# A change to a kernel

A Trainium2 kernel in raw Bass. Each change is traced through the code before it is run; then its result is given, and at the end why.

## The inputs

From the reference program:

~~~python
D_MODEL = 1024
BATCH = 1
SEQ = 1024
DEPTH = 1
DEC_BATCH = 8
DEC_SEQ = 1
PAST_LEN = 4096
PAGE_SIZE = 128
D_CONV = 512
CONV_W = 3
N_HEADS = 8
Q_LORA = 384
KV_LORA = 256
NOPE_DIM = 64
ROPE_DIM = 32
V_DIM = 64
QK_DIM = NOPE_DIM + ROPE_DIM
ROPE_BASE = 10000.0
ATTN_SCALE = QK_DIM ** -0.5
Q_BLOCK = 128
N_GROUPS = 4
EXP_PER_GROUP = 8
N_EXPERTS = N_GROUPS * EXP_PER_GROUP
TOP_K = 2
D_EXPERT = 512
MOE_BLOCK = 128
DN_ALPHA = (2 * DEPTH) ** 0.25
DN_BETA = (8 * DEPTH) ** -0.25
LN_EPS = 1e-5
RMS_EPS = 1e-6
_IN_SPLITS = (D_CONV, 2 * D_CONV, 3 * D_CONV, 3 * D_CONV + Q_LORA,
              3 * D_CONV + Q_LORA + KV_LORA, 3 * D_CONV + Q_LORA + KV_LORA + ROPE_DIM,
              3 * D_CONV + Q_LORA + KV_LORA + ROPE_DIM + D_MODEL)
IN_COLS = 3 * D_CONV + Q_LORA + KV_LORA + ROPE_DIM + 2 * D_MODEL
kernel_name = 'hybrid_conv_mla_hmoe_step'
~~~

The reference program's inputs, by name, type and shape:

~~~text
x_prompt: float32 [1, 1024, 1024]
x_sample: float32 [8, 1, 1024]
cache_ckv: float32 [1, 320, 128, 256]
cache_krope: float32 [1, 320, 128, 32]
state_conv: float32 [1, 8, 2, 512]
page_table: int32 [8, 32]
w_in: float32 [1, 1024, 4256]
conv_w: float32 [1, 3, 512]
q_norm_g: float32 [1, 384]
w_uq: float32 [1, 384, 768]
kv_norm_g: float32 [1, 256]
w_uk: float32 [1, 256, 8, 64]
w_uv: float32 [1, 256, 8, 64]
w_br_conv: float32 [1, 512, 1024]
w_br_attn: float32 [1, 512, 1024]
w_o: float32 [1, 1024, 1024]
ln1_g: float32 [1, 1024]
ln1_b: float32 [1, 1024]
router_w_group: float32 [1, 1024, 4]
router_b_group: float32 [1, 4]
router_w_expert: float32 [1, 1024, 32]
router_b_expert: float32 [1, 32]
w_gate: float32 [1, 32, 1024, 512]
w_up: float32 [1, 32, 1024, 512]
w_down: float32 [1, 32, 512, 1024]
ln2_g: float32 [1, 1024]
ln2_b: float32 [1, 1024]
~~~

## The kernel

This version passes the check below. Parts that the changes do not touch are left out, as marked.

~~~python
from contextlib import ExitStack
import numpy as np
import concourse.bass as bass
from concourse import mybir
F32 = mybir.dt.float32
I32 = mybir.dt.int32
U32 = mybir.dt.uint32
ALU = mybir.AluOpType
ACT = mybir.ActivationFunctionType
AX_X = mybir.AxisListType.X
ds = bass.ds
P = 128
D = 1024
SEQ = 1024
NS = 8
T = SEQ + NS
NT = SEQ // P + 1
KD = D // P
DC = 512
NH = 8
QL_ = 384
CL = 256
NOPE, ROPE, VD = 64, 32, 64
# ... lines 24 to 28 left out
NLD = NPG // RT
# ... lines 30 to 32 left out
NE = NG * EG
FE = 512
ALPHA = 2.0 ** 0.25
LN_EPS, RMS_EPS = 1e-5, 1e-6
NOVER = (2 * T - 1) // P
NBLK = NE + NOVER
# ... lines 39 to 50 left out
        self.eng, self.sem, self.base, self.n = eng, sem, 0, 0
    def link(self, ins):
        self.n += 1
        ins.then_inc(self.sem, 1)
        self.eng.wait_ge(self.sem, self.base + self.n)
# ... lines 56 to 61 left out
def build(nc, a):
    ctx = ExitStack()
    with ctx:
        def sem(name):
            return ctx.enter_context(nc.semaphore(name))
        arena = ctx.enter_context(nc.sbuf_tensor("arena", [P, 53200], F32))
        psum = ctx.enter_context(nc.psum_tensor("psum", [P, 8, 512], F32))
        ctx.enter_context(nc.allow_non_contiguous_dma(reason="small vectors laid out over partitions"))
        def at(off, *shape):
            n = int(np.prod(shape))
            v = arena[:, off:off + n]
            if len(shape) == 2:
                v = v.rearrange("p (a b) -> p a b", b=shape[1])
            if len(shape) == 3:
                v = v.rearrange("p (a b c) -> p a b c", b=shape[1], c=shape[2])
            return v
        class Zone:
            def __init__(self, lo, hi):
                self.o, self.hi = lo, hi
            def __call__(self, *shape):
                v = at(self.o, *shape)
                self.o += int(np.prod(shape))
                assert self.o <= self.hi, (self.o, self.hi)
                return v
        Z0, Z1, Z2, Z3, Z4, END = 0, 9216, 17472, 25664, 50240, 53200
# ... lines 87 to 155 left out
        mT = at(Z1, KD, T)
        wo_sb = at(Z2, KD, D)
        z = Zone(HALF_W, Z4)
        xr = z(3, D)
        ln_t = z(2, D)
        ln1g, ln1b = z(D), z(D)
        hT = z(2, KD, P)
# ... lines 163 to 170 stand in the diff
        act_t = z(FE)
        hid = z(2, FE)
# ... lines 173 to 182 stand in the diff
        fin = h_sb
        ln2g, ln2b = at(oh_at, D), at(oh_at + D, D)
        z = Zone(Z4, END)
        ident = z(P)
# ... lines 187 to 226 left out
        wts, p_sum = z(2, NT), z(NT)
        d_f, slot_of = z(2, NT), z(2, NT)
        tok_i, tok_f = z(NT), z(NT)
# ... lines 230 to 235 stand in the diff
        x_ld = [sem(f"x_ld{i}") for i in range(3)]
        xt_done = sem("xt_done")
        xt_act, xt_dve = sem("xt_act"), sem("xt_dve")
# ... lines 239 to 255 left out
        wgate_ld = [sem(f"wgate_ld{i}") for i in range(4)]
# ... lines 257 to 285 left out
        ln1_ld = sem("ln1_ld")
        wo_done, r_dve, var_dve, sd_act = sem("wo_done"), sem("r_dve"), sem("var_dve"), sem("sd_act")
        h_dve, h_out = sem("h_dve"), sem("h_out")
# ... lines 289 to 295 stand in the diff
        th_done, th_act, d_done, y_act, y_dve = sem("th_done"), sem("th_act"), sem("d_done"), sem("y_act"), sem("y_dve")
        rows_out, sums_whole = sem("rows_out"), sem("sums_whole")
        xg_clear = sem("xg_clear")
        ow_ld, ox_ld, ov_out = sem("ow_ld"), sem("ox_ld"), sem("ov_out")
        wt_rdy, ws_done, ws_dve = sem("wt_rdy"), sem("ws_done"), sem("ws_dve")
# ... lines 301 to 304 left out
        ah_act, ah_out = sem("ah_act"), [sem("ah_out0"), sem("ah_out1")]
        gates = nc.dram_tensor("gates", (KD, 2, P, T), F32).ap()
        h_rows = nc.dram_tensor("h_rows", (T, D), F32).ap()
        rec_rows = nc.dram_tensor("rec_rows", (NH * (SEQ // P), P), F32).ap()
        sums = nc.dram_tensor("sums", (T + P, D), F32).ap()
        block = ctx.enter_context(nc.Block())
        NQ = SEQ // P
        FB = 2
        def fill_ps(rows=P, lo=0):
# ... lines 314 to 323 left out
            return 3 * hh + b + (6 + 18 * (p - 1) + 11 if p else 0)
        def fills_before(i, k):
            return (PRE if i or k >= 0 else 0) + sum(map(sum, PAIR_FILLS[:i])) + sum(PAIR_FILLS[i][:max(k, 0)])
# ... lines 327 to 332 stand in the diff
        def slot_of_fill(m):
            n = m - PRE_FILLS
            if n < 0:
                return (-1, 0)
            b, n = divmod(n, sum(FILLS))
# ... lines 338 to 348 left out
        def bset(s, rows=P, lo=0):
            return psum[lo:lo + rows, 3 * s:3 * s + 3, 0:SP3]
        @block.sync
        def _(sp):
# ... lines 353 to 382 left out
            def load_gate(p, s):
                col = (C_GC, C_GA)[s % 2] + (2 * p + s // 2) * P
                sp.dma_start(wring[:, s, :, :], w_in[:, :, col:col + P]).then_inc(wgate_ld[s], 16)
# ... lines 386 to 423 left out
            for hh in range(2):
                one = rec_rows.rearrange("(c h i) q -> h c (i q)", h=2, i=NQ)[hh]
                sp.dma_start(rec_all[VD * hh:VD * (hh + 1)], one.partition_broadcast(VD)).then_inc(rec_ld, 16)
# ... lines 427 to 432 left out
            def load_branch(j, par):
                for g, w in enumerate((w_bc, w_ba)):
                    sp.dma_start(wring[:, 2 * par + g, 0:4, :], w[:, :, ds(j * P, P)]).then_inc(wgate_ld[2 * par + g], 16)
                    sp.dma_start(gate_in[:, 2 * par + g, :], gates[ds(j, 1), g, :, :].rearrange("a p n -> (a p) n")).then_inc(gate_ld[2 * par + g], 16)
# ... lines 437 to 459 left out
            sp.dma_start(ln1b, a["ln1_b"][0].partition_broadcast(P)).then_inc(ln1_ld, 16)
            sp.dma_start(w_r[:, :, 0:NG], rw("router_w_group")).then_inc(ln1_ld, 16)
# ... lines 462 to 476 stand in the diff
                if t + 3 < NT:
                    load_residual(t + 3)
            sp.wait_ge(lg_done, NT)
# ... lines 480 to 490 stand in the diff
                with sp.Fori(0, NOVER) as o:
                    on = sp.value_load(ov_on[0:1, ds(o, 1)].bitcast(I32), min_val=0, max_val=1)
# ... lines 493 to 500 stand in the diff
                r = rows_of(t)
                sp.dma_start(fin[0:r, t, :], sums[t * P:t * P + r, :]).then_inc(f_ld[t], 16)
# ... lines 503 to 506 left out
            sp.wait_ge(h_out, 16 * NT)
# ... lines 508 to 516 left out
        def _(pool):
            pool.memset(ident, 0.0).then_inc(pool_const, 1)
# ... lines 519 to 539 left out
            pool.dma_start(pt_i.bitcast(I32), a["page_table"].rearrange("b (g q) -> q (b g)", q=RT)).then_inc(idx_i, 16)
            pool.memset(sel, 1.0).then_inc(pool_sel, 1)
            pool.iota(row_i.bitcast(I32), pattern=[[0, 1]], base=0, channel_multiplier=1).then_inc(pool_sel, 1)
            pool.wait_ge(pool_sel, 1)
            RW = P // RT
            pool.affine_select(out=sel, in_=sel, compare_op=ALU.is_ge, fill=0.0, base=0, pattern=[[1, P]], channel_multiplier=-RW).then_inc(pool_sel, 1)
            pool.wait_ge(pool_sel, 3)
            pool.affine_select(out=sel, in_=sel, compare_op=ALU.is_ge, fill=0.0, base=RW - 1, pattern=[[-1, P]], channel_multiplier=RW).then_inc(pool_sel, 1)
# ... lines 548 to 550 left out
            def load_cache(b):
                for g in range(NLD):
                    off = bass.IndirectOffsetOnAxis(ap=cache_idx[:, b * NLD + g:b * NLD + g + 1].bitcast(U32), axis=0)
                    pool.indirect_dma_start(kn[b % 2][:, g, :, :].rearrange("p r c -> p (r c)"), None, ckv_rows, off).then_inc(kn_ld[b % 2][g], 16)
                    pool.indirect_dma_start(kr_in[b % 2][:, g, :], None, kr_rows, off).then_inc(kn_ld[b % 2][g], 16)
# ... lines 556 to 569 left out
            pool.wait_ge(m_dve, KD)
            for v, c in ((m1, 0.0), (m2, 0.0), (m12, 0.0), (cum[:, 0, :], 0.0), (gx, 0.0), (lg, -3e38)):
# ... lines 572 to 601 stand in the diff
                for o in range(NOVER):
                    with pool.If(pool.value_load(ov_on[0:1, o:o + 1].bitcast(I32), min_val=0, max_val=1)):
                        if o > 0:
                            pool.wait_ge(te_done, NE + o)
                        gather_block(NE + o, 0, ox_ld)
                        pool.wait_ge(y_act, NE + o + 1)
                        add_rows(NE + o, 0, ov_out)
# ... lines 609 to 611 left out
            for t in range(NT):
                v = fin[0:rows_of(t), t, :]
                pool.wait_ge(g_dve, t + 1)
                pool.tensor_tensor(v, v, ln2b[0:rows_of(t)], ALU.add).then_inc(f_pool, 1)
        @block.tensor
        def _(pe):
            mm = nc.tensor.matmul
# ... lines 619 to 644 left out
            for n in range(NPRE):
# ... lines 646 to 658 left out
                if n == SUM_KV + 2:
                    pe.wait_ge(pool_sel, 4)
                    pe.wait_ge(idx_f, 1)
                    mm(psum[:, 7, 0:NS * NLD], sel, pt_f, start=True, stop=True).then_inc(idx_done, 1)
# ... lines 663 to 920 left out
            with pe.Fori(0, KD // 2) as i:
                for par in range(2):
                    j = 2 * i + par
                    for g, (src, free) in enumerate(((convT, yc_dve), (oT, ya_dve))):
                        pe.wait_ge(wgate_ld[2 * par + g], 16 * (NH // 2) + 16 * i + 16)
# ... lines 926 to 961 left out
            mm(psum[:, 0, 0:NT * NE], tri, every(m12), start=True, stop=False)
            mm(psum[:, 0, 0:NT * NE], ones, every(cum[:, 0:NT, :]), start=False, stop=True)
            mm(psum[:, 1, 0:NE], ones, cum[:, NT, :], start=True, stop=True).then_inc(pos_done, 1)
            for n in range(2 * NT):
                r = rows_of(n % NT)
# ... lines 967 to 988 stand in the diff
                for n in range(2 * NT):
# ... lines 990 to 1031 stand in the diff
                with pe.Fori(0, NOVER) as o:
                    on = pe.value_load(ov_on[0:1, ds(o, 1)].bitcast(I32), min_val=0, max_val=1)
                    with pe.If(on):
                        pe.wait_ge(ox_ld, 16 * o + 16)
                        pe.wait_ge(y_act, NE + o)
# ... lines 1037 to 1048 stand in the diff
                r = rows_of(t)
                act.wait_ge(xt_done, 2 * t + 1)
                nc.scalar.copy(xT[:, 0:4, t * P:t * P + r],
                               psum[:, 2 * (t % 2), :].rearrange("p (k n) -> p k n", n=P)[:, :, 0:r]).then_inc(xt_act, 1)
            for k, dsts in enumerate((((0, ckvT[:, 0, :]), (1, ckvT[:, 1, :])), ((4, cqT[:, 0, :]), (5, cqT[:, 1, :]), (6, cqT[:, 2, :])))):
                for n, dst in dsts:
                    act.wait_ge(proj_done, n + 1)
                    nc.scalar.copy(third(dst), bset(n % 2)).then_inc(setev[n % 2], 1)
                act.wait_ge(setev[1], (SUM_KV, SUM_Q)[k] // 2 + 1)
                nc.scalar.activation(rs[:, k, :], rs[:, k, :], ACT.Sqrt).then_inc(std_ready, 1)
            for t in range(NT):
                r = rows_of(t)
                if t < NQ:
                    act.wait_ge(v_done, t + 1)
                    nc.scalar.copy(v_sb[:, t, :, :], psum[:, t % 2, :].rearrange("p (h d) -> p h d", d=VD)).then_inc(v_act, 1)
# ... lines 1064 to 1066 left out
                nc.scalar.copy(nat[0:r, t % 2, :], psum[0:r, 6 + t % 2, 0:CL + ROPE]).then_inc(nat_ev, 1)
            def gates_left(p, lo, hi):
                for j in range(3 * 4):
                    if lo <= KD * j + KD - 1 < hi:
# ... lines 1071 to 1075 left out
                        nc.scalar.copy(gate_st[s % 2][:, b * SP3:(b + 1) * SP3], psum[:, GB + n % 3, 0:SP3]).then_inc(chunk_act, 1)
            def q_left(p, hh, b):
# ... lines 1078 to 1081 left out
                nc.scalar.copy(qT[:, hh, b * SP3:(b + 1) * SP3], psum[:, GB + n % 3, 0:SP3]).then_inc(chunk_act, 1)
            def k_left(p):
                act.wait_ge(k_done, p + 1)
                nc.scalar.copy(kT[0:NOPE, 0, :], scores_ps(0)[0:NOPE]).then_inc(k_act, 1)
# ... lines 1086 to 1092 left out
            def turned_left(p, i, hh):
                act.wait_ge(pt_done, 2 * (NQ * p + i) + hh + 1)
                w = min((i + 1) * P, 512)
                nc.scalar.copy(probT[:, hh, 0:w // P, :].rearrange("p k n -> p (k n)"), psum[:, 2 * hh, 0:w]).then_inc(pt_act, 1)
# ... lines 1097 to 1141 left out
            def rope_turned(b, half):
                act.wait_ge(krt_done, 2 * b + half + 1)
                nc.scalar.copy(krt_s[:, half, :], psum[:, 5, :]).then_inc(krt_act, 1)
# ... lines 1145 to 1148 left out
            def probs_left(b):
                act.wait_ge(spt_done, b + 1)
                nc.scalar.copy(s_probT[:, 0:4, :, :].rearrange("p g q h -> p (g q h)"), psum[:, 6, :]).then_inc(spt_left, 1)
# ... lines 1152 to 1180 left out
            nc.scalar.activation(c_w[0:NS], c_dif[0:NS], ACT.Exp, scale=SCALE).then_inc(small_left, 1)
            act.wait_ge(ue_done, 1)
            nc.scalar.copy(uend_nat[0:10, :], psum[0:10, 1, :]).then_inc(ue_ev, 1)
            with act.Fori(0, KD // 2) as i:
                for par in range(2):
                    for g in range(2):
                        act.wait_ge(gate_ld[2 * par + g], GATE_BASE[2 * par + g] + 16 * i + 16)
                        nc.scalar.activation(gate_in[:, 2 * par + g, :], gate_in[:, 2 * par + g, :], ACT.Sigmoid).then_inc(sg_act, 1)
            for t in range(NT):
# ... lines 1190 to 1195 left out
                for n in range(2):
                    ins = nc.scalar.copy(hT[:, t % 2, 4 * n:4 * n + 4, 0:r], psum[:, 4 + n, :].rearrange("p (k n) -> p k n", n=P)[:, :, 0:r])
                ins.then_inc(ht_act, 1)
                if t >= 2:
                    act.wait_ge(ah_out[t % 2], 16 * (t // 2))
                nc.scalar.mul(ah[0:r, t % 2, :], h_sb[0:r, t, :], ALPHA).then_inc(ah_act, 1)
                act.wait_ge(ah_act, t + 1)
# ... lines 1203 to 1245 stand in the diff
                    on = act.value_load(ov_on[0:1, ds(o, 1)].bitcast(I32), min_val=0, max_val=1)
                    with act.If(on):
                        act.wait_ge(te_done, NE + o + 1)
                        rows_turned(0, (0, 1)).then_inc(te_act, 1)
                        act.wait_ge(g_done, NE + o + 1)
                        gate_sig().then_inc(gs_act, 1)
                        act.wait_ge(th_done, NE + o + 1)
                        hidden_turned(0).then_inc(th_act, 1)
                        act.wait_ge(d_done, NE + o + 1)
                        act.wait_ge(ov_out, 16 * o)
                        weighted(NE + o, 0, 0)
                        weighted(NE + o, 0, 1).then_inc(y_act, 1)
            for t in range(NT):
# ... lines 1259 to 1263 left out
                nc.scalar.activation(v, v, ACT.Identity, bias=rsm[0:r, t % 2, 3:4], scale=rsm[0:r, t % 2, 2:3]).then_inc(n_act, 1)
        @block.vector
        def _(dve):
            chain = Chain(dve, dve_chain)
            link = chain.link
            tt, stt = nc.vector.tensor_tensor, nc.vector.scalar_tensor_tensor
# ... lines 1270 to 1284 left out
            for k, (xs, g, n, width, at_step) in enumerate(((ckvT, kvg, 2, CL, SUM_KV), (cqT, qg, 3, QL_, SUM_Q))):
                if k == 1:
# ... lines 1287 to 1293 left out
                    nc.vector.tensor_copy(pt_f, pt_i.bitcast(I32)).then_inc(idx_f, 1)
                    for c in range(3):
                        if c == 2:
                            dve.wait_ge(idx_done, 1)
                            nc.vector.tensor_scalar(cache_idx.bitcast(I32), psum[:, 7, 0:NS * NLD], float(P // RT), row_f, ALU.mult, ALU.add).then_inc(idx_ready, 1)
# ... lines 1299 to 1301 left out
                nc.vector.tensor_scalar(third(rs[:, k, :]), bset(1), 1.0 / width, RMS_EPS, ALU.mult, ALU.add).then_inc(setev[1], 1)
# ... lines 1303 to 1475 left out
            with dve.Fori(0, KD // 2) as i:
                chain.enter(i, 0)
                for par in range(2):
# ... lines 1479 to 1487 left out
                    tt(mT[:, ds(j, 1), :].rearrange("p a n -> p (a n)"), gate_in[:, 2 * par, :], gate_in[:, 2 * par + 1, :], ALU.add).then_inc(m_dve, 1)
# ... lines 1489 to 1494 left out
            ts = nc.vector.tensor_scalar
# ... lines 1496 to 1500 left out
            def norm1(t):
# ... lines 1502 to 1505 left out
                stt(out=v, in0=xr[0:r, t % 3, :], scalar=ALPHA, in1=psum[0:r, 2 * s:2 * s + 2, :].rearrange("p b n -> p (b n)"), op0=ALU.mult, op1=ALU.add).then_inc(r_dve, 1)
# ... lines 1507 to 1512 left out
                tt(h_sb[0:r, t, :], v, ln1b[0:r], ALU.add).then_inc(h_dve, 1)
            def choose(t):
# ... lines 1515 to 1518 left out
                tt(le[0:r], let, r_bias[0:r, NG:NG + NE], ALU.add).then_inc(lg_dve, 1)
# ... lines 1520 to 1532 left out
                link(tt(m12[0:r, t, :], m1[0:r, t, :], m2[0:r, t, :], ALU.add))
                tt(cum[:, t + 1, :], cum[:, t, :], m12[:, t, :], ALU.add).then_inc(sel_dve, 1)
# ... lines 1535 to 1537 left out
            for t in range(1, NT):
                norm1(t)
# ... lines 1540 to 1549 stand in the diff
                link(nc.vector.tensor_copy(ob[:, 1 - cur, 0:step], ob[:, cur, 0:step]))
                link(tt(ob[:, 1 - cur, step:NE], ob[:, cur, step:NE], ob[:, cur, 0:NE - step], ALU.add))
# ... lines 1552 to 1563 stand in the diff
                link(nc.vector.tensor_reduce(d_f[:, k, :], r_t, AX_X, ALU.add))
            link(nc.vector.tensor_copy(slot_of.bitcast(I32), d_f))
            link(ts(row_i2.bitcast(I32), slot_of.bitcast(I32), P - 1, None, ALU.bitwise_and))
            link(ts(blk_i.bitcast(I32), slot_of.bitcast(I32), 7, None, ALU.logical_shift_right))
            link(nc.vector.tensor_copy(row_f2, row_i2.bitcast(I32)))
            link(nc.vector.tensor_copy(blk_f, blk_i.bitcast(I32)))
            wide = lambda v, c: v.rearrange("p k (t o) -> p (k t) o", o=1).broadcast_to([P, 2 * NT, c])
# ... lines 1571 to 1574 left out
            for n in range(0, 2 * NT, OH):
                tt(oh_row[:, n:n + OH, :], iota_f.rearrange("p (o c) -> p o c", o=1).broadcast_to([P, OH, P]),
                   wide(row_f2, P)[:, n:n + OH, :], ALU.is_equal).then_inc(oh_dve, 1)
            over_o = lambda v: v.rearrange("p (o e) -> p o e", o=1).broadcast_to([P, NOVER, NE])
            link(tt(o_cmp, over_o(total), iota_f[:, 0:NOVER].rearrange("p (o e) -> p o e", e=1).broadcast_to([P, NOVER, NE]), ALU.is_le))
            link(nc.vector.tensor_reduce(ov_f, o_cmp, AX_X, ALU.add))
# ... lines 1581 to 1586 stand in the diff
            dve.wait_ge(gx_act, 1)
            e2 = gx[:, :, NG:NG + 1].rearrange("p t o -> p (t o)")
            link(nc.vector.tensor_reduce(p_sum, gx[:, :, 0:NG], AX_X, ALU.add))
            link(ts(wts[:, 0, :], e2, 1.0, None, ALU.add))
            link(tt(wts[:, 0, :], wts[:, 0, :], p_sum, ALU.mult))
# ... lines 1592 to 1633 stand in the diff
                    on = dve.value_load(ov_on[0:1, ds(o, 1)].bitcast(I32), min_val=0, max_val=1)
                    with dve.If(on):
                        dve.wait_ge(gs_act, NE + o + 1)
                        tt(act_t, sig, psum[:, 2, :], ALU.mult).then_inc(gm_dve, 1)
                        dve.wait_ge(gm_dve, NE + o + 1)
                        dve.wait_ge(u_done, NE + o + 1)
                        tt(hid[:, 0, :], act_t, psum[:, 3, :], ALU.mult).then_inc(hu_dve, 1)
# ... lines 1641 to 1645 left out
            def factors(t):
# ... lines 1647 to 1649 left out
                stt(out=rsm[0:r, s, 3:4], in0=mv[0:r, s, 0:1], scalar=-1.0, in1=rsm[0:r, s, 2:3], op0=ALU.mult, op1=ALU.mult).then_inc(nb_dve, 1)
# ... lines 1651 to 1669 left out
def rope_tables():
    pos = np.concatenate([np.arange(SEQ), np.full(NS, PAST)]).astype(np.float32)
    half = ROPE // 2
# ... lines 1673 to 1690 left out
~~~

## The check

Each version is built for the chip and then run in the instruction-level simulator with its race detector on. The run must end, and the outputs must be finite and agree with the reference within bounds. A version can fail by a data race, a semaphore race, a deadlock, NaN or inf, wrong values, a read of memory that it has not written, or a refusal by the build. The simulator fills memory that was never written with NaN and refuses most reads of bytes that still belong to an earlier tile. The race detector takes semaphore waits and drains, with what follows from them, as order. Queue order serves between TensorE's matmuls and transposes, except in the row-tile case below; on another engine it does not order a compute instruction's write after an earlier compute instruction's read, whatever the distance. It also counts as data races, when nothing orders them, two engines on one PSUM bank and 32-partition quadrant, reads included; two matmuls from different row tiles of one tiling mode into one bank and quadrant; and two Pool instructions in which different Q7 cores both read or both write the same 16 partitions, the cores being counted from each operand's start partition. A wait on an engine's compute instruction covers its earlier compute instructions. Most reads of SBUF or PSUM bytes last written under another tensor's name are refused, padding included.

## Change 1, to the kernel above

~~~diff
--- before.py
+++ after.py
@@ -163,8 +163,9 @@
         w_r = z(KD, NG + NE)
         ah = z(2, D)
         z = Zone(Z3, Z4)
-        we = [(z(KD, FE), z(KD, FE), z(4, D)) for _ in range(2)]
-        z = Zone(Z1, Z3)
+        MAT = KD * FE
+        ring_at = [Z3 + i * MAT for i in range(6)] + [Z0, Z0 + MAT, Z3 - 64 - 2 * MAT, Z3 - 64 - MAT]
+        z = Zone(Z0 + 2 * MAT, Z3)
         xg = z(2, D)
         xgT = z(2, KD, P)
         sig = z(FE)
@@ -173,10 +174,13 @@
         hhT = z(2, 4, P)
         yo = z(2, D)
         oh_at = z.o
+        assert oh_at == ring_at[8]
         oh_row = z(2 * NT, P)
         oh_blk, oh_w = z(2 * NT, NBLK), z(2 * NT, NBLK)
         r_pos, r_d, r_t = z(NT, NE), z(NT, NE), z(NT, NE)
         extra, skip, ob = z(NE), z(NE), z(2, NE)
+        count, key, rank, cap = z(NE), z(NE), z(NE), z(NE)
+        r_cmp = z(NE, NE)
         o_cmp = z(NOVER, NE)
         row_i2, blk_i = z(2, NT), z(2, NT)
         row_f2, blk_f = z(2, NT), z(2, NT)
@@ -230,6 +234,7 @@
         iota_i, iota_f = z(P), z(P)
         blk_tok, w_slot = z(NBLK), z(NBLK)
         pad_row, blk_pad = z(1), z(NBLK)
+        order = z(NE)
         ov_f, ov_e, ov_on = z(NOVER), z(NOVER), z(NOVER)
         consts_in = sem("consts_in")
         pool_const = sem("pool_const")
@@ -289,7 +294,9 @@
         ht_done, ht_act, lg_done, lg_dve = sem("ht_done"), sem("ht_act"), sem("lg_done"), sem("lg_dve")
         pool_rt, sel_dve, gx_act = sem("pool_rt"), sem("sel_dve"), sem("gx_act")
         pos_done, oh_dve, tb_done, blk_dve = sem("pos_done"), sem("oh_dve"), sem("tb_done"), sem("blk_dve")
-        we_ld = [[sem(f"we_ld{p}{m}") for m in range(3)] for p in range(2)]
+        we_ld = [sem(f"we_ld{i}") for i in range(6)] + wgate_ld
+        WE_BASE = [0] * 6 + [16 * (NH // 2 + KD // 2)] * 4
+        ord_dve = sem("ord_dve")
         xg_ld = [sem("xg_ld0"), sem("xg_ld1")]
         te_done, te_act, te_dve = sem("te_done"), sem("te_act"), sem("te_dve")
         g_done, u_done, gs_act, gm_dve, hu_dve = sem("g_done"), sem("u_done"), sem("gs_act"), sem("gm_dve"), sem("hu_dve")
@@ -327,6 +334,21 @@
         def right_halves(n):
             p, rest = divmod(n + 1, 2 * NQ)
             return NQ * p + max(0, rest - NQ)
+        FIXED, FULL = 2, 20
+        RANK = list(range(FIXED))
+        for f, l in zip(range(FIXED, FULL, 3), range(FULL, NE, 2)):
+            RANK += [f, f + 1, l, f + 2, l + 1]
+        assert sorted(RANK) == list(range(NE))
+        RING = len(ring_at)
+        def full(n):
+            return RANK[n] < FULL
+        def room(n):
+            return P if full(n) else P // 2
+        def ring(j):
+            v = at(ring_at[j % RING], MAT)
+            return v.rearrange("p (k n) -> p k n", n=D if j % 3 == 2 else FE)
+        def landed(j):
+            return WE_BASE[j % RING] + 16 * (j // RING + 1)
         w_in = a["w_in"][0].rearrange("(k p) n -> p k n", p=P)
         FILLS = (5, 4, 3, 1, 4, 2, 4, 2, 6)
         PRE_FILLS, N_FILLS = 24, 12 * 3 * KD
@@ -462,15 +484,15 @@
             sp.dma_start(w_r[:, :, NG:NG + NE], rw("router_w_expert")).then_inc(ln1_ld, 16)
             sp.dma_start(r_bias[:, 0:NG], a["router_b_group"][0].partition_broadcast(P)).then_inc(ln1_ld, 16)
             sp.dma_start(r_bias[:, NG:NG + NE], a["router_b_expert"][0].partition_broadcast(P)).then_inc(ln1_ld, 16)
-            def weights(e):
-                one = lambda n: a[n][0, ds(e, 1)].rearrange("o (p k) n -> p (o k) n", p=P)
-                return one("w_gate"), one("w_up"), one("w_down")
-            def load_expert(e, par, used=True):
-                for m, w in enumerate(weights(e)):
-                    if used:
-                        sp.wait_ge((g_done, u_done, d_done)[m], e - 1)
-                    sp.dma_start(we[par][m], w).then_inc(we_ld[par][m], 16)
-            load_expert(0, 0, used=False)
+            def matrix(m, e):
+                return a[("w_gate", "w_up", "w_down")[m]][0, ds(e, 1)].rearrange("o (p k) n -> p (o k) n", p=P)
+            def load_matrix(j, e):
+                if j >= RING:
+                    n, m = divmod(j - RING, 3)
+                    sp.wait_ge((g_done, u_done, d_done)[m], n + 1)
+                sp.dma_start(ring(j), matrix(j % 3, e)).then_inc(we_ld[j % RING], 16)
+            for m in range(3):
+                load_matrix(m, 0)
             for t in range(NT):
                 sp.wait_ge(h_dve, t + 1)
                 sp.dma_start(h_rows[t * P:t * P + rows_of(t), :], h_sb[0:rows_of(t), t, :]).then_inc(h_out, 16)
@@ -480,11 +502,17 @@
             sp.wait_ge(h_dve, NT)
             for q in range(2):
                 sp.wait_ge(ah_out[q], 16 * ((NT - q + 1) // 2))
-            load_expert(1, 1, used=False)
-            with sp.Fori(0, NE // 2 - 1) as i:
-                for par in range(2):
-                    load_expert(2 * i + 2 + par, par)
-            sp.wait_ge(ws_dve, 1)
+            for m in range(3):
+                load_matrix(3 + m, 1)
+            sp.wait_ge(h_out, 16 * NT)
+            sp.wait_ge(ord_dve, 1)
+            for n in range(2, NE):
+                e = sp.value_load(order[0:1, RANK[n]:RANK[n] + 1].bitcast(I32), min_val=0, max_val=NE - 1)
+                for m in range(3):
+                    if 3 * n + m == 8:
+                        sp.wait_ge(ws_dve, 1)
+                    load_matrix(3 * n + m, e)
+            sp.wait_ge(d_done, NE - 2)
             sp.dma_start(ln2g, a["ln2_g"][0].partition_broadcast(P)).then_inc(ln1_ld, 16)
             sp.dma_start(ln2b, a["ln2_b"][0].partition_broadcast(P)).then_inc(ln1_ld, 16)
             with sp.If(sp.value_load(ov_on[0:1, 0:1].bitcast(I32), min_val=0, max_val=1)):
@@ -493,8 +521,8 @@
                     with sp.If(on):
                         e = sp.value_load(ov_e[0:1, ds(o, 1)].bitcast(I32), min_val=0, max_val=NE - 1)
                         sp.wait_ge(d_done, NE + o)
-                        for m, w in enumerate(weights(e)):
-                            sp.dma_start(we[0][m], w).then_inc(ow_ld, 16)
+                        for m in range(3):
+                            sp.dma_start(ring(m), matrix(m, e)).then_inc(ow_ld, 16)
             sp.wait_ge(sums_whole, 1)
             sp.wait_ge(h_out, 16 * NT)
             for t in range(NT):
@@ -572,30 +600,31 @@
                 pool.memset(v, c).then_inc(pool_rt, 1)
             pool.iota(iota_i.bitcast(I32), pattern=[[1, P]], base=0, channel_multiplier=0).then_inc(pool_rt, 1)
             pool.iota(tok_i.bitcast(I32), pattern=[[P, NT]], base=1, channel_multiplier=1).then_inc(pool_rt, 1)
-            def gather_block(blk, par, loaded):
-                off = bass.IndirectOffsetOnAxis(ap=blk_tok[:, blk:blk + 1].bitcast(U32), axis=0)
-                pool.indirect_dma_start(xg[:, par, :], None, h_rows, off, bounds_check=T - 1, oob_is_err=False).then_inc(loaded, 16)
-            def add_rows(blk, par, out):
-                off = bass.IndirectOffsetOnAxis(ap=blk_tok[:, blk:blk + 1].bitcast(U32), axis=0)
-                pool.indirect_dma_start(sums, off, yo[:, par, :], None, compute_op=ALU.add).then_inc(out, 16)
+            def gather_block(blk, par, loaded, rows=P):
+                off = bass.IndirectOffsetOnAxis(ap=blk_tok[0:rows, blk:blk + 1].bitcast(U32), axis=0)
+                pool.indirect_dma_start(xg[0:rows, par, :], None, h_rows, off, bounds_check=T - 1, oob_is_err=False).then_inc(loaded, 16)
+            def add_rows(blk, par, out, rows=P):
+                off = bass.IndirectOffsetOnAxis(ap=blk_tok[0:rows, blk:blk + 1].bitcast(U32), axis=0)
+                pool.indirect_dma_start(sums, off, yo[0:rows, par, :], None, compute_op=ALU.add).then_inc(out, 16)
             pool.wait_ge(pos_done, 1)
+            pool.wait_ge(h_out, 16 * NT)
+            pool.wait_ge(ah_act, NT)
             pool.memset(xg, 0.0).then_inc(xg_clear, 1)
             pool.wait_ge(xg_clear, 1)
             pool.wait_ge(blk_dve, 1)
-            pool.wait_ge(h_out, 16 * NT)
             for q in range(2):
                 pool.wait_ge(ah_out[q], 16 * ((NT - q + 1) // 2))
             for e in range(NE + 4):
                 if e < NE:
                     if e >= 2:
                         pool.wait_ge(te_done, e - 1)
-                    gather_block(e, e % 2, xg_ld[e % 2])
+                    gather_block(RANK[e], e % 2, xg_ld[e % 2], room(e))
                 if e >= 4:
                     pool.wait_ge(y_act, e - 3)
                     pool.wait_ge(y_dve, e - 3)
                     if e >= 5:
                         pool.wait_ge(rows_out, 16 * (e - 4))
-                    add_rows(e - 4, e % 2, rows_out)
+                    add_rows(RANK[e - 4], e % 2, rows_out, room(e - 4))
             pool.wait_ge(te_done, NE)
             pool.wait_ge(rows_out, 16 * NE)
             with pool.If(pool.value_load(ov_on[0:1, 0:1].bitcast(I32), min_val=0, max_val=1)):
@@ -967,22 +996,32 @@
                 pe.wait_ge(oh_dve, n // OH + 1)
                 ins = mm(psum[:, 2, 0:NBLK], oh_row[0:r, n, :], oh_blk[0:r, n, :], start=(n == 0), stop=(n == 2 * NT - 1))
             ins.then_inc(tb_done, 1)
-            def turn_block(par):
+            def turn_block(par, rows=P):
                 for k in range(KD):
-                    ins = nc.tensor.transpose(psum[:, k // 4, (k % 4) * P:(k % 4 + 1) * P], xg[:, par, k:D:KD], ident)
+                    ins = nc.tensor.transpose(psum[:, k // 4, (k % 4) * P:(k % 4) * P + rows], xg[0:rows, par, k:D:KD], ident[0:rows, 0:rows])
                 return ins
             def up(bank, w, xpar):
                 for k in range(KD):
                     ins = mm(psum[:, bank, :], xgT[:, xpar, k, :], w[:, k, :], start=(k == 0), stop=(k == KD - 1))
                 return ins
-            def turn_hidden(par):
+            def up_halves(wg, wu, xpar):
+                for k in range(KD):
+                    g = mm(psum[0:64, 2, :], xgT[:, xpar, k, 0:64], wg[:, k, :], start=(k == 0), stop=(k == KD - 1))
+                    u = mm(psum[64:P, 3, :], xgT[:, xpar, k, 0:64], wu[:, k, :], start=(k == 0), stop=(k == KD - 1))
+                return g, u
+            def turn_hidden(par, rows=P):
                 for k in range(4):
-                    ins = nc.tensor.transpose(psum[:, 4, k * P:(k + 1) * P], hid[:, par, k:FE:4], ident)
+                    ins = nc.tensor.transpose(psum[:, 4, k * P:k * P + rows], hid[0:rows, par, k:FE:4], ident[0:rows, 0:rows])
                 return ins
             def down(w, par):
                 for k in range(4):
                     for n in range(2):
                         ins = mm(psum[:, 5 + n, :], hhT[:, par, k, :], w[:, k, n * 512:(n + 1) * 512], start=(k == 0), stop=(k == 3))
+                return ins
+            def down_halves(w, par):
+                for k in range(4):
+                    for n in range(2):
+                        ins = mm(psum[64 * n:64 * n + 64, 5 + n, :], hhT[:, par, k, 0:64], w[:, k, n * 512:(n + 1) * 512], start=(k == 0), stop=(k == 3))
                 return ins
             def slot_weights():
                 pe.wait_ge(wt_rdy, 1)
@@ -990,42 +1029,45 @@
                     r = rows_of(n % NT)
                     ins = mm(psum[:, 7, 0:NBLK], oh_row[0:r, n, :], oh_w[0:r, n, :], start=(n == 0), stop=(n == 2 * NT - 1))
                 ins.then_inc(ws_done, 1)
-            def expert(e, half, par, first=False, last=False):
-                pe.wait_ge(we_ld[par][0], 16 * half + 16)
-                pe.wait_ge(te_act, e + 1)
-                pe.wait_ge(te_dve, e + 1)
-                pe.wait_ge(gm_dve, e)
-                up(2, we[par][0], par).then_inc(g_done, 1)
-                pe.wait_ge(we_ld[par][1], 16 * half + 16)
-                pe.wait_ge(hu_dve, e)
-                up(3, we[par][1], par).then_inc(u_done, 1)
-                if not last:
-                    pe.wait_ge(xg_ld[1 - par], 16 * (half + par) + 16)
-                    turn_block(1 - par).then_inc(te_done, 1)
-                if not first:
-                    pe.wait_ge(we_ld[1 - par][2], 16 * (half + par - 1) + 16)
-                    pe.wait_ge(th_act, e)
-                    pe.wait_ge(y_act, e - 1)
-                    pe.wait_ge(y_dve, e - 1)
-                    down(we[1 - par][2], 1 - par).then_inc(d_done, 1)
+            def gate_up(n):
+                pe.wait_ge(we_ld[3 * n % RING], landed(3 * n))
+                pe.wait_ge(te_act, n + 1)
+                pe.wait_ge(te_dve, n + 1)
+                pe.wait_ge(gm_dve, n)
+                if full(n):
+                    up(2, ring(3 * n), n % 2).then_inc(g_done, 1)
+                    pe.wait_ge(we_ld[(3 * n + 1) % RING], landed(3 * n + 1))
+                    pe.wait_ge(hu_dve, n)
+                    up(3, ring(3 * n + 1), n % 2).then_inc(u_done, 1)
+                else:
+                    pe.wait_ge(we_ld[(3 * n + 1) % RING], landed(3 * n + 1))
+                    pe.wait_ge(hu_dve, n)
+                    g, u = up_halves(ring(3 * n), ring(3 * n + 1), n % 2)
+                    g.then_inc(g_done, 1)
+                    u.then_inc(u_done, 1)
+            def rows_in(n):
+                pe.wait_ge(xg_ld[n % 2], 16 * (n // 2 + 1))
+                turn_block(n % 2, room(n)).then_inc(te_done, 1)
+            def down_proj(n):
+                pe.wait_ge(we_ld[(3 * n + 2) % RING], landed(3 * n + 2))
+                pe.wait_ge(th_act, n + 1)
+                pe.wait_ge(y_act, n)
+                pe.wait_ge(y_dve, n)
+                (down if full(n) else down_halves)(ring(3 * n + 2), n % 2).then_inc(d_done, 1)
+            pe.wait_ge(blk_dve, 1)
+            rows_in(0)
+            for n in range(NE):
+                gate_up(n)
+                if n + 1 < NE:
+                    rows_in(n + 1)
+                if n:
+                    down_proj(n - 1)
                 else:
                     slot_weights()
-                pe.wait_ge(hu_dve, e + 1)
-                pe.wait_ge(th_act, e)
-                turn_hidden(par).then_inc(th_done, 1)
-            pe.wait_ge(blk_dve, 1)
-            pe.wait_ge(xg_ld[0], 16)
-            turn_block(0).then_inc(te_done, 1)
-            expert(0, 0, 0, first=True)
-            with pe.Fori(0, NE // 2 - 1) as i:
-                expert(2 * i + 1, i, 1)
-                expert(2 * i + 2, i + 1, 0)
-            expert(NE - 1, NE // 2 - 1, 1, last=True)
-            pe.wait_ge(we_ld[1][2], 16 * (NE // 2))
-            pe.wait_ge(th_act, NE)
-            pe.wait_ge(y_act, NE - 1)
-            pe.wait_ge(y_dve, NE - 1)
-            down(we[1][2], 1).then_inc(d_done, 1)
+                pe.wait_ge(hu_dve, n + 1)
+                pe.wait_ge(th_act, n)
+                turn_hidden(n % 2, room(n)).then_inc(th_done, 1)
+            down_proj(NE - 1)
             pe.wait_ge(y_act, NE)
             pe.wait_ge(y_dve, NE)
             with pe.If(pe.value_load(ov_on[0:1, 0:1].bitcast(I32), min_val=0, max_val=1)):
@@ -1037,12 +1079,12 @@
                         turn_block(0).then_inc(te_done, 1)
                         pe.wait_ge(te_act, NE + o + 1)
                         pe.wait_ge(ow_ld, 48 * o + 48)
-                        up(2, we[0][0], 0).then_inc(g_done, 1)
-                        up(3, we[0][1], 0).then_inc(u_done, 1)
+                        up(2, ring(0), 0).then_inc(g_done, 1)
+                        up(3, ring(1), 0).then_inc(u_done, 1)
                         pe.wait_ge(hu_dve, NE + o + 1)
                         turn_hidden(0).then_inc(th_done, 1)
                         pe.wait_ge(th_act, NE + o + 1)
-                        down(we[0][2], 0).then_inc(d_done, 1)
+                        down(ring(2), 0).then_inc(d_done, 1)
         @block.scalar
         def _(act):
             for t in range(NT):
@@ -1203,43 +1245,39 @@
                 act.dma_start(sums[t * P:t * P + r, :], ah[0:r, t % 2, :]).then_inc(ah_out[t % 2], 16)
             act.wait_ge(sel_dve, NT)
             nc.scalar.activation(gx, gx, ACT.Exp).then_inc(gx_act, 1)
-            def rows_turned(par, banks):
+            def rows_turned(par, banks, rows=P):
                 for n in banks:
-                    ins = nc.scalar.copy(xgT[:, par, 4 * n:4 * n + 4, :].rearrange("p k n -> p (k n)"), psum[:, n, :])
+                    ins = nc.scalar.copy(xgT[:, par, 4 * n:4 * n + 4, 0:rows], psum[:, n, :].rearrange("p (k n) -> p k n", n=P)[:, :, 0:rows])
                 return ins
-            def gate_sig():
-                return nc.scalar.activation(sig, psum[:, 2, :], ACT.Sigmoid)
-            def hidden_turned(par):
-                return nc.scalar.copy(hhT[:, par, :, :].rearrange("p k n -> p (k n)"), psum[:, 4, :])
+            def gate_sig(rows=P):
+                return nc.scalar.activation(sig[0:rows], psum[0:rows, 2, :], ACT.Sigmoid)
+            def hidden_turned(par, rows=P):
+                return nc.scalar.copy(hhT[:, par, :, 0:rows], psum[:, 4, :].rearrange("p (k n) -> p k n", n=P)[:, :, 0:rows])
             def weighted(blk, par, n):
                 return nc.scalar.activation(yo[:, par, n * 512:(n + 1) * 512], psum[:, 5 + n, :], ACT.Copy, scale=w_slot[:, ds(blk, 1)])
-            def down_out(e, par, reuse=True):
-                act.wait_ge(d_done, e + 1)
-                if reuse:
-                    act.wait_ge(rows_out, 16 * (e - 1))
-                weighted(e, par, 0).then_inc(y_act, 1)
-            def act_expert(e, par, first=False, last=False, reuse=True):
-                act.wait_ge(g_done, e + 1)
-                act.wait_ge(gm_dve, e)
-                gate_sig().then_inc(gs_act, 1)
-                if not last:
-                    act.wait_ge(te_done, e + 2)
-                    rows_turned(1 - par, (0,)).then_inc(te_act, 1)
-                if not first:
-                    down_out(e - 1, 1 - par, reuse)
-                act.wait_ge(th_done, e + 1)
-                hidden_turned(par).then_inc(th_act, 1)
-            act.wait_ge(te_done, 1)
-            rows_turned(0, (0,)).then_inc(te_act, 1)
-            act_expert(0, 0, first=True)
-            act.wait_ge(ws_dve, 1)
-            act_expert(1, 1, reuse=False)
-            act_expert(2, 0, reuse=False)
-            with act.Fori(1, NE // 2 - 1) as i:
-                act_expert(2 * i + 1, 1)
-                act_expert(2 * i + 2, 0)
-            act_expert(NE - 1, 1, last=True)
-            down_out(NE - 1, 1)
+            def down_out(n):
+                act.wait_ge(d_done, n + 1)
+                if n >= 2:
+                    act.wait_ge(rows_out, 16 * (n - 1))
+                r, c = room(n), RANK[n]
+                nc.scalar.activation(yo[0:r, n % 2, 0:512], psum[0:r, 5, :], ACT.Copy, scale=w_slot[0:r, c:c + 1]).then_inc(y_act, 1)
+            def rows_left(n):
+                act.wait_ge(te_done, n + 1)
+                rows_turned(n % 2, (0,), room(n)).then_inc(te_act, 1)
+            rows_left(0)
+            for n in range(NE):
+                act.wait_ge(g_done, n + 1)
+                act.wait_ge(gm_dve, n)
+                gate_sig(room(n)).then_inc(gs_act, 1)
+                if n + 1 < NE:
+                    rows_left(n + 1)
+                if n == 1:
+                    act.wait_ge(ws_dve, 2)
+                if n:
+                    down_out(n - 1)
+                act.wait_ge(th_done, n + 1)
+                hidden_turned(n % 2, room(n)).then_inc(th_act, 1)
+            down_out(NE - 1)
             act.wait_ge(rows_out, 16 * NE)
             with act.If(act.value_load(ov_on[0:1, 0:1].bitcast(I32), min_val=0, max_val=1)):
                 with act.Fori(0, NOVER) as o:
@@ -1540,10 +1578,20 @@
                 choose(t - 1)
             choose(NT - 1)
             dve.wait_ge(pos_done, 1)
+            to_e = lambda v: v.rearrange("p (o e) -> p o e", o=1).broadcast_to([P, NE, NE])
+            of_e = lambda v: v.rearrange("p (e o) -> p e o", o=1).broadcast_to([P, NE, NE])
+            link(stt(out=key, in0=psum[:, 1, 0:NE], scalar=float(NE), in1=iota_f[:, 0:NE], op0=ALU.mult, op1=ALU.subtract))
+            for e in range(FIXED):
+                link(nc.vector.memset(key[:, e:e + 1], float(4 * T * NE - e)))
+            link(tt(r_cmp, to_e(key), of_e(key), ALU.is_gt))
+            link(nc.vector.tensor_reduce(rank, r_cmp, AX_X, ALU.add))
+            link(ts(cap, rank, float(FULL), float(P // 2), ALU.is_lt, ALU.mult))
+            link(ts(cap, cap, float(P // 2), None, ALU.add))
+            link(tt(count, psum[:, 1, 0:NE], cap, ALU.subtract))
             link(nc.vector.tensor_copy(r_pos.rearrange("p t e -> p (t e)"), psum[:, 0, 0:NT * NE]))
             link(nc.vector.memset(extra, 0.0))
-            for j in range(1, -(-T // P)):
-                link(stt(out=extra, in0=psum[:, 1, 0:NE], scalar=float(P * j), in1=extra, op0=ALU.is_gt, op1=ALU.add))
+            for j in range(-(-T // P)):
+                link(stt(out=extra, in0=count, scalar=float(P * j), in1=extra, op0=ALU.is_gt, op1=ALU.add))
             link(nc.vector.tensor_copy(ob[:, 0, :], extra))
             step, cur = 1, 0
             while step < NE:
@@ -1552,12 +1600,13 @@
                 step, cur = 2 * step, 1 - cur
             total = ob[:, cur, :]
             link(tt(skip, total, extra, ALU.subtract))
-            link(tt(skip, skip, iota_f[:, 0:NE], ALU.subtract))
-            link(ts(skip, skip, float(NE - 1), float(P), ALU.add, ALU.mult))
+            link(tt(skip, skip, rank, ALU.subtract))
+            link(ts(skip, skip, float(NE), float(P), ALU.add, ALU.mult))
+            link(tt(skip, skip, cap, ALU.subtract))
             over_t = lambda v: v.rearrange("p (o e) -> p o e", o=1).broadcast_to([P, NT, NE])
-            link(ts(r_t, r_pos, float(P), None, ALU.is_ge))
+            link(tt(r_t, r_pos, over_t(cap), ALU.is_ge))
             link(tt(r_t, r_t, over_t(skip), ALU.mult))
-            link(stt(out=r_d, in0=over_t(iota_f[:, 0:NE]), scalar=float(P), in1=r_pos, op0=ALU.mult, op1=ALU.add))
+            link(stt(out=r_d, in0=over_t(rank), scalar=float(P), in1=r_pos, op0=ALU.mult, op1=ALU.add))
             link(tt(r_d, r_d, r_t, ALU.add))
             for k, m in enumerate((m1, m2)):
                 link(tt(r_t, r_d, m, ALU.mult))
@@ -1581,6 +1630,10 @@
             link(ts(ov_e.bitcast(I32), ov_f, float(NE - 1), None, ALU.min))
             link(ts(ov_on.bitcast(I32), iota_f[:, 0:NOVER], total[:, NE - 1:NE], None, ALU.is_lt))
             link(ts(pad_row, tok_f[:, 0:1], float(T), None, ALU.add))
+            link(tt(r_cmp, to_e(rank), of_e(iota_f[:, 0:NE]), ALU.is_equal))
+            link(tt(r_cmp, r_cmp, to_e(iota_f[:, 0:NE]), ALU.mult))
+            link(nc.vector.tensor_reduce(key, r_cmp, AX_X, ALU.add))
+            nc.vector.tensor_copy(order.bitcast(I32), key).then_inc(ord_dve, 1)
             dve.wait_ge(tb_done, 1)
             link(ts(blk_pad, psum[:, 2, 0:NBLK], 0.0, pad_row, ALU.is_equal, ALU.mult))
             stt(out=blk_tok.bitcast(I32), in0=psum[:, 2, 0:NBLK], scalar=-1.0, in1=blk_pad, op0=ALU.add, op1=ALU.add).then_inc(blk_dve, 1)
@@ -1592,42 +1645,46 @@
             link(nc.vector.reciprocal(wts[:, 0, :], wts[:, 0, :]))
             link(tt(wts[:, 1, :], wts[:, 0, :], e2, ALU.mult))
             tt(oh_w, oh_w, wide(wts, NBLK), ALU.mult).then_inc(wt_rdy, 1)
-            def swiglu(e, par):
-                dve.wait_ge(gs_act, e + 1)
-                tt(act_t, sig, psum[:, 2, :], ALU.mult).then_inc(gm_dve, 1)
-                dve.wait_ge(gm_dve, e + 1)
-                dve.wait_ge(u_done, e + 1)
-                tt(hid[:, par, :], act_t, psum[:, 3, :], ALU.mult).then_inc(hu_dve, 1)
-            def rows_right(e, par):
-                dve.wait_ge(te_done, e + 1)
-                nc.vector.tensor_copy(xgT[:, par, 4:8, :].rearrange("p k n -> p (k n)"), psum[:, 1, :]).then_inc(te_dve, 1)
-            def down_right(e, par, reuse=True):
-                dve.wait_ge(d_done, e + 1)
-                if reuse:
-                    dve.wait_ge(rows_out, 16 * (e - 1))
-                ts(yo[:, par, 512:D], psum[:, 6, :], w_slot[:, ds(e, 1)], None, ALU.mult).then_inc(y_dve, 1)
-            def dve_expert(e, par, reuse=True):
-                dve.wait_ge(th_done, e - 1)
-                swiglu(e, par)
-                rows_right(e + 1, 1 - par)
-                down_right(e - 1, 1 - par, reuse)
-            rows_right(0, 0)
-            swiglu(0, 0)
-            rows_right(1, 1)
-            dve.wait_ge(ws_done, 1)
-            nc.vector.tensor_copy(w_slot, psum[:, 7, 0:NBLK]).then_inc(ws_dve, 1)
-            dve.wait_ge(ws_dve, 1)
-            swiglu(1, 1)
-            rows_right(2, 0)
-            down_right(0, 0, reuse=False)
-            dve_expert(2, 0, reuse=False)
-            with dve.Fori(1, NE // 2 - 1) as i:
-                for par in (1, 0):
-                    dve_expert(2 * i + 1 if par else 2 * i + 2, par)
-            dve.wait_ge(th_done, NE - 2)
-            swiglu(NE - 1, 1)
-            down_right(NE - 2, 0)
-            down_right(NE - 1, 1)
+            def swiglu(n):
+                dve.wait_ge(gs_act, n + 1)
+                if full(n):
+                    tt(act_t, sig, psum[:, 2, :], ALU.mult).then_inc(gm_dve, 1)
+                else:
+                    tt(act_t[64:P], sig[0:64], psum[0:64, 2, :], ALU.mult).then_inc(gm_dve, 1)
+                dve.wait_ge(gm_dve, n + 1)
+                dve.wait_ge(u_done, n + 1)
+                if full(n):
+                    tt(hid[:, n % 2, :], act_t, psum[:, 3, :], ALU.mult).then_inc(hu_dve, 1)
+                else:
+                    tt(hid[0:64, n % 2, :], act_t[64:P], psum[64:P, 3, :], ALU.mult).then_inc(hu_dve, 1)
+            def rows_right(n):
+                dve.wait_ge(te_done, n + 1)
+                r = room(n)
+                nc.vector.tensor_copy(xgT[:, n % 2, 4:8, 0:r], psum[:, 1, :].rearrange("p (k n) -> p k n", n=P)[:, :, 0:r]).then_inc(te_dve, 1)
+            def down_right(n):
+                dve.wait_ge(d_done, n + 1)
+                if n >= 2:
+                    dve.wait_ge(rows_out, 16 * (n - 1))
+                c, r = RANK[n], room(n)
+                lo = P - r
+                ts(yo[0:r, n % 2, 512:D], psum[lo:lo + r, 6, :], w_slot[lo:lo + r, c:c + 1], None, ALU.mult).then_inc(y_dve, 1)
+            rows_right(0)
+            for n in range(NE):
+                if n >= 2:
+                    dve.wait_ge(th_done, n - 1)
+                swiglu(n)
+                if n + 1 < NE:
+                    rows_right(n + 1)
+                if n == 0:
+                    dve.wait_ge(ws_done, 1)
+                    nc.vector.tensor_copy(w_slot, psum[:, 7, 0:NBLK]).then_inc(ws_dve, 1)
+                    dve.wait_ge(ws_dve, 1)
+                    nc.vector.tensor_copy(w_slot[64:P, FULL:NE], w_slot[0:64, FULL:NE]).then_inc(ws_dve, 1)
+                if n == 1:
+                    dve.wait_ge(ws_dve, 2)
+                if n:
+                    down_right(n - 1)
+            down_right(NE - 1)
             dve.wait_ge(th_done, NE)
             with dve.If(dve.value_load(ov_on[0:1, 0:1].bitcast(I32), min_val=0, max_val=1)):
                 with dve.Fori(0, NOVER) as o:
~~~

### Trace

1. The diff in order:
- Layout: two expert buffers become a ten-slot ring of 4096-float matrices; xg and its neighbours move to start at Z0+8192; count, key, rank, cap, r_cmp and order are added.
- Semaphores: we_ld becomes six plus the four wgate_ld with a base; ord_dve is new.
- Helpers: RANK, full, room, ring, landed.
- SP: matrices loaded by ring index and by the expert read from order; the ln2 loads wait later; overflow uses ring(0..2).
- Pool: gathers and adds take 64 or 128 rows; xg clear waits on h_out and ah_act.
- PE: 64-row transposes, up_halves (banks 2, 3), down_halves (banks 5, 6), unrolled loop.
- ACT: row-limited copies, unrolled.
- DVE: ranking, capacities, order, half-block swiglu, w_slot copied to partitions 64 to 127.

2. Layout. MAT = 4096. Ring 0 to 5 fill Z3=25664 to 50240=Z4. Ring 6, 7 cover 0 to 8192; ring 8 is 17408 to 21504, ring 9 is 21504 to 25600. The zone: xg 8192, xgT 10240, sig 12288, act_t 12800, hid 13312, hhT 14336, yo 15360 to 17408, so the assert on `oh_at` holds. Then oh_row to 19712, oh_blk and oh_w (18*48 each) to 21440, r_* to 22304, extra/skip/ob to 22432, four vectors to 22560, r_cmp to 23584, o_cmp to 24096, the last vectors to 24168: below Z3. The Z4 zone gains 32 floats; its total cannot be formed from the printed lines.

3. Does a ring load overwrite live bytes? Slots 6 and 7 lie on what the size of Z0 to Z1 (9216 = NT*D) suggests is h_sb. SP first waits h_out 16*NT, both ah_out, and ord_dve, which follows pos_done and so PE's transposes. Slots 8 and 9 hold one-hots and routing scratch. j=8 waits `ws_dve` 1, whose copy follows ws_done (PE has read oh_row, oh_w) and all earlier DVE scratch work. j=9 is behind it in SP's program.

4. Does xg's clear hit h_sb? xg[:,0] covers 8192 to 9216, tile t=8. Its readers are the PE transposes (pos_done), the store (h_out) and the ACT multiply (`ah_act` NT), all waited before the memset. mT from 9216 is read by PE before pos_done. oh_row now overlaps mT's tail, and DVE writes it after pos_done. Ordered.

5. Ring semaphores. wgate_ld takes NH//2=4 gate loads and KD//2=4 branch loads; the PE wait in the branch loop ends at 64+48+16=128, equal to WE_BASE. j=6 then lands at 144. For j=10: divmod(0,3) gives g_done 1, the reader of j=0. j=37: (27) gives n=9, m=0. j=95: 85 gives n=28, m=1, u_done 29. Each reload follows PE's wait on the previous value, so no two loads of one slot are in flight. ln2 over slot 8: its last tenants are j=88, 89 (slot 9), expert 29; d_done 30 covers both.

6. Deadlock? j=8 needs ws_dve, which needs slot_weights in PE's n=0 trip, needing only j=0, 1 and the second gather. ACT at n=1 waits ws_dve 2, produced by DVE in its n=0 trip. SP at j=9 waits nothing further; j=10 needs g_done 1. The last trip n=31 needs j up to 95. All advance.

7. Ranking. key = 32*count - e, with experts 0 and 1 forced to 132096 and 132095, above 66048 and exact in fp32. r_cmp[e,e'] = key[e'] > key[e], summed over e', gives distinct ranks. RANK begins 0, 1, 2, 3, 20, 4, 21 and is asserted to be a permutation. SP's fixed loads for n=0, 1 use experts 0, 1, which match. order[r] sums e where rank[e]=r: correct. order is written by DVE, and SP waits ord_dve.

8. Slots. pos < cap goes to rank*128+pos; beyond, skip gives (32 + earlier extras)*128 + pos - cap. extra now sums j=0..8 over count-cap: a ceiling division by 128. Can half blocks push past NOVER=16? A half-capacity expert overflows only if at least 18 others exceed 64, so twelve half overflows cost about 1950 of 2064 assignments and leave room for one more. 16 suffices.

9. iota_f is used earlier than `skip` did. Every line from `choose(NT - 1)` to the old use is printed without a producer, so it is produced earlier. Closed.

10. Half blocks on PE. Transposes take 64 rows with ident[0:64,0:64], output [128,64], all on row tile 0. up_halves writes psum[0:64] bank 2 and psum[64:128] bank 3, separate banks, full K, so each has its own zero region. down_halves writes bank 5 low and bank 6 high; DVE reads psum[64:128,6] with w_slot[64:128], ACT the low half. Readers take only the 64 columns or rows written.

11. DVE operands. `tt(act_t[64:P], sig[0:64], psum[0:64, 2, :])` and the hid product each have one SBUF and one PSUM input, so neither the Trainium skill's rule on two SBUF inputs from different quadrants nor its limit of one PSUM tensor input on the Vector engine is met. Outputs shift by 64 partitions at a quadrant start. w_slot[64:P, 20:32] is written before ws_dve 2, and RANK values of half blocks are exactly 20 to 31.

12. Is act_t rewritten before the previous hid product has read it? swiglu(n) waits gs_act, after g_done n+1, after PE's te_dve n+1. That increment is rows_right(n), issued on DVE after swiglu(n-1), so the wait covers the read. hid waits th_done n-1; hhT is rewritten after d_done n-1; xgT after te_done n+2, behind up(n-1). yo waits rows_out 16*(n-1), the add of block n-2.

13. Pool. gather n waits te_done n-1; adds are serial by rows_out. Pads point at T+p, unique and within sums; the bounds check skips them, and xg was cleared, so stale rows are finite with weight zero. Overflow fills all 128 rows through default arguments and loads ring(0..2) only after d_done 32.

14. At the end fin covers rings 6, 7 and xg[:,0]; its loads wait sums_whole, whose producer lines are left out, as are SP register limits for thirty value loads.

15. No fault follows from the printed lines. The riskiest new access is the load into slot 8 over oh_row and oh_w, closed by `sp.wait_ge(ws_dve, 1)`. What remains is the unprinted Z4 budget and the builder's registers. The forecast is a pass.

Verdict before the run: it passes the check (chance of passing: 77 in 100).

### Result

The version passed the check. It also gave the right result on a Trainium2 chip.

## Why change 1 passed

A near version failed with a data race:

~~~text
RaceCondition: Single-core race (core 0)
WRITE(arena) without proper synchronization with prior op READ(arena) which is Activation instruction #400, but this WRITE is only synchronized with Activation instructions through #399.
Prior Instruction I-8838 : ACT Activation wait:S[ah_out0]>=64 out=[dt.float32@arena_set+47456:[[53200, 8], [1, 1024]]] in=[dt.float32@arena_set+8192:[[53200, 8], [1, 1024]], 0, 1.189207115002721, 0] func=ActivationFunctionType.Identity  update:S[ah_act]++1
Current Instruction I-1271 :  PL Memset wait:S[h_out]>=144 out=[dt.float32@arena_set+8192:[[53200, 128], [1, 2048]]] mode=Const constant=0  update:S[xg_clear]++1
~~~

From that version to this one:

~~~diff
--- before.py
+++ after.py
@@ -609,4 +609,5 @@
             pool.wait_ge(pos_done, 1)
             pool.wait_ge(h_out, 16 * NT)
+            pool.wait_ge(ah_act, NT)
             pool.memset(xg, 0.0).then_inc(xg_clear, 1)
             pool.wait_ge(xg_clear, 1)
~~~

The riskiest place is the clear of `xg`. The change moves it to `Z0 + 2 * MAT` = 8192, where two 1024-float halves reach 10240. The near version's message shows ACT reading floats 8192 to 9216 on 8 partitions, the last residual tile (t = 8), and Pool's memset writing 2048 floats from 8192 on 128 partitions. The old zone began at Z1 = 9216, above that tile.

Directly before the memset, the near version waited only for `pos_done` and `h_out` at 16*NT = 144. `h_out` counts SP's stores of the tile, not ACT's read. The message says the wait chain covers Activation only through #399, while `nc.scalar.mul(ah[0:r, t % 2, :], h_sb[0:r, t, :], ALPHA)` is #400. The `ah_out` waits stand after the memset, so they came too late.

`pool.wait_ge(ah_act, NT)` waits for the ninth such multiply, and the run passes. The deciding rule, from the code and the message, is that the write needs a wait that covers the last reader; here the completion of another reader, SP's store, is no substitute. The skill pages likewise call engines independent processors. The chip run also gave the right result; the near version on a chip is not run.

The trace in hindsight. The forecast was right. Step 4 decided it: it named all three readers of tile 8, including "the ACT multiply (`ah_act` NT)", the one the near version left uncovered.

One false word: step 6 says slot_weights is reached "needing only j=0, 1 and the second gather". It also begins with `pe.wait_ge(wt_rdy, 1)`, and the first gather is needed; no cycle follows, since DVE issues `wt_rdy` before its expert loop.

Steps 3, 9 and 14 leaned on left-out lines: the `h_sb` placement, the producer of `iota_f`, and `sums_whole`. The pass settles the Z4 space, register and `sums_whole` doubts for this run. Step 8 tried one distribution only; two experts with 1032 assignments each need 8 + 8 = 16 extra blocks, which still fits, not run.

To carry over. When a buffer is moved onto bytes with several earlier readers, check before its first write that some wait covers each reader's last access, not only the stores out of those bytes.
